# A change to a kernel

A Trainium2 kernel in raw Bass. Each change is traced through the code before it is run; then its result is given, and at the end why.

## The inputs

From the reference program:

~~~python
D_MODEL = 1024
BATCH = 1
SEQ = 256
DEPTH = 2
CONV_WIDTH = 512
CONV_HEADS = 8
CONV_HEAD_DIM = CONV_WIDTH // CONV_HEADS
CONV_K = 3
GMLP_WIDTH = 512
GMLP_HEADS = 4
GMLP_HEAD_DIM = GMLP_WIDTH // GMLP_HEADS
CHUNK = 128
MIX_WIDTH = CONV_WIDTH + GMLP_WIDTH
IN_PROJ_WIDTH = 3 * CONV_WIDTH + 2 * GMLP_WIDTH
D_FF_DENSE = 2816
N_EXPERTS = 8
TOP_K = 2
D_FF_EXPERT = 3584
N_DENSE = (DEPTH + 1) // 2
N_MOE = DEPTH // 2
ALPHA = (2 * DEPTH) ** 0.25
BETA = (8 * DEPTH) ** -0.25
LN_EPS = 1e-5
RMS_EPS = 1e-6
kernel_name = "hybrid_conv_sgu_moe_deepnorm"
_drawn_inputs = setup_inputs
def setup_inputs(seed: int = 0) -> dict:
    key = jax.random.key(seed)
    ks = jax.random.split(key, 24)
    n = jax.random.normal
    f32 = jnp.float32
    return {
        "x": n(ks[0], (BATCH, SEQ, D_MODEL), f32),
        "w_in": n(ks[1], (DEPTH, D_MODEL, IN_PROJ_WIDTH), f32) * D_MODEL ** -0.5,
        "conv_w": n(ks[2], (DEPTH, CONV_K, CONV_WIDTH), f32) * CONV_K ** -0.5,
        "v_g": 1.0 + 0.01 * n(ks[3], (DEPTH, GMLP_WIDTH), f32),
        "v_b": 0.01 * n(ks[4], (DEPTH, GMLP_WIDTH), f32),
        "w_s": n(ks[5], (DEPTH, GMLP_HEADS, CHUNK, CHUNK), f32) * CHUNK ** -0.5,
        "b_s": 1.0 + 0.01 * n(ks[6], (DEPTH, GMLP_HEADS, CHUNK), f32),
        "out_g": 1.0 + 0.01 * n(ks[7], (DEPTH, MIX_WIDTH), f32),
        "w_out": n(ks[8], (DEPTH, MIX_WIDTH, D_MODEL), f32) * (BETA * MIX_WIDTH ** -0.5),
        "ln1_g": 1.0 + 0.01 * n(ks[9], (DEPTH, D_MODEL), f32),
        "ln1_b": 0.01 * n(ks[10], (DEPTH, D_MODEL), f32),
        "ln2_g": 1.0 + 0.01 * n(ks[11], (DEPTH, D_MODEL), f32),
        "ln2_b": 0.01 * n(ks[12], (DEPTH, D_MODEL), f32),
        "w_gate": n(ks[13], (N_DENSE, D_MODEL, D_FF_DENSE), f32) * D_MODEL ** -0.5,
        "w_up": n(ks[14], (N_DENSE, D_MODEL, D_FF_DENSE), f32) * D_MODEL ** -0.5,
        "w_down": n(ks[15], (N_DENSE, D_FF_DENSE, D_MODEL), f32) * (BETA * D_FF_DENSE ** -0.5),
        "w_router": n(ks[16], (N_MOE, D_MODEL, N_EXPERTS), f32) * D_MODEL ** -0.5,
        "we_gate": n(ks[17], (N_MOE, N_EXPERTS, D_MODEL, D_FF_EXPERT), f32) * D_MODEL ** -0.5,
        "we_up": n(ks[18], (N_MOE, N_EXPERTS, D_MODEL, D_FF_EXPERT), f32) * D_MODEL ** -0.5,
        "we_down": n(ks[19], (N_MOE, N_EXPERTS, D_FF_EXPERT, D_MODEL), f32) * (BETA * D_FF_EXPERT ** -0.5),
    }
def setup_inputs(seed=0):
    import zlib
    import numpy as np
    out = dict(_drawn_inputs(seed))
    spreads = {}
    factors = {'v_g': 8.0,
     'v_b': 8.0,
     'b_s': 8.0,
     'out_g': 8.0,
     'ln1_g': 3.076,
     'ln1_b': 2.963,
     'ln2_g': 3.458,
     'ln2_b': 3.134}
    for name, (base, spread) in spreads.items():
        noise = np.random.default_rng([zlib.crc32(name.encode()), seed]).standard_normal(out[name].shape)
        drawn = base * np.exp(spread * noise) if base else spread * noise
        out[name] = __import__('jax').numpy.asarray(drawn.astype(out[name].dtype))
    for name, factor in factors.items():
        out[name] = (out[name] * factor).astype(out[name].dtype)
    return out
~~~

## The kernel

This version passes the check below. Parts that the changes do not touch are left out, as marked.

~~~python
import concourse.bass as bass
from concourse import mybir
from contextlib import ExitStack
P = 128
BANK = 512
DEPTH = 2
ALPHA = (2 * DEPTH) ** 0.25
LN_EPS = 1e-5
RMS_EPS = 1e-6
TINY = 2.0 ** -126
TOP_K = 2
def hybrid_trunk_kernel(nc, x_in, w_in, conv_w, v_g, v_b, w_s, b_s, out_g, w_out, ln1_g, ln1_b, ln2_g, ln2_b,
# ... lines 13 to 20 left out
    _, TOK, D = x_in.shape
    NT = TOK // P
    KD = D // P
    CW = conv_w.shape[2]
    TAPS = conv_w.shape[1]
    CB = CW // P
# ... lines 27 to 34 left out
    PARTS = 4
    HALF = 2 * P
    COL = 512
    MIX = 2 * 5 + 4
    GROUPS = FF_D // HALF
# ... lines 40 to 43 left out
    DENSE_AT = MIX
    MIX1_AT = DENSE_AT + 3 * GROUPS
# ... lines 46 to 59 left out
    with ctx:
        def sb(name, shape, dt=f32):
            return ctx.enter_context(nc.sbuf_tensor(name, shape, dt))
        def sem(name):
            return ctx.enter_context(nc.semaphore(name))
        raw = sb("raw", [P, RING, PIECE])
        w_hi = sb("w_hi", [P, PARTS, PIECE], f32r)
        w_lo = sb("w_lo", [P, PARTS, PIECE], f32r)
        x = sb("x", [P, NT, D])
        t_both = sb("t_both", [P, 2 * KD * TOK], f32r)
        a_hi = sb("a_hi", [P, KD * TOK], f32r)
        a_lo = sb("a_lo", [P, KD * TOK], f32r)
        pick = sb("pick", [P, NT, 2, P], f32r)
        ln_rows = sb("ln_rows", [P, 2, D])
# ... lines 74 to 80 stand in the diff
        chan_rows = sb("chan_rows", [N_CHAN, P])
        chan = sb("chan", [P, 64])
        wr = sb("wr", [P, KD, E])
        slot_iota = sb("slot_iota", [P, TOK])
        margin = sb("margin", [P, E, E])
        mask = sb("mask", [P, NT, E], f32r)
        small = sb("small", [P, 208])
# ... lines 88 to 91 left out
        with ExitStack() as mixers:
            def early(name, shape):
                return mixers.enter_context(nc.sbuf_tensor(name, shape, f32))
# ... lines 95 to 104 left out
        more_rows = sb("more_rows", [P, D])
        slot_rows = nc.dram_tensor("slot_rows", [(E - 1) * P, D], f32, kind="Internal").ap()
        token_rows = nc.dram_tensor("token_rows", [TOK, D], f32, kind="Internal").ap()
        v = work[:, 0:1024].rearrange("p (n c) -> p n c", n=NT)
        gmlp_sq = work[:, 0:1024].rearrange("p (c t) -> p c t", c=CB)
        cg = work[:, 1024:2048].rearrange("p (c t) -> p c t", c=CB)
# ... lines 111 to 117 stand in the diff
        ws_raw = y_work[:, 0:1024].rearrange("p (l s) -> p l s", s=P)
        silu_buf = y_work[:, 0:1024].rearrange("p (i c t) -> p i c t", i=2, c=2)
        h_buf = y_work[:, 1024:2048].rearrange("p (i c t) -> p i c t", i=2, c=2)
        silu_e = y_work[:, 0:1024].rearrange("p (i f) -> p i f", i=2)
# ... lines 122 to 128 left out
        squared = work[:, 3088:4112]
        before_whole, ones_whole = work[:, 3088:3216], work[:, 3216:3344]
        ids_whole = work[:, 3344:3344 + 2 * NT].rearrange("p (n i) -> p n i", n=NT)
        centred = y_work[:, :].rearrange("p (n d) -> p n d", n=NT)
# ... lines 133 to 143 left out
        stats = small[:, 0:12]
        mv = [small[:, 12:14], small[:, 14:16]]
        var_eps = small[:, 16:20]
# ... lines 147 to 149 left out
        eps_ln = small[:, 26:27]
        row_sums = small[:, 182:186]
        neg_mean = small[:, 186:188]
        squares = small[:, 188:190]
# ... lines 154 to 179 left out
        accp = ctx.enter_context(nc.psum_tensor("accp", [P, 4, BANK], f32))
        turn = ctx.enter_context(nc.psum_tensor("turn", [P, 4, BANK], f32))
# ... lines 182 to 187 left out
        slot_filled = [sem(f"slot_filled{i}") for i in range(RING)]
        rows_copied, h_turned = sem("rows_copied"), sem("h_turned")
        vrows_reloaded, ln_reloaded = sem("vrows_reloaded"), sem("ln_reloaded")
        hi_done, split_done, piece_used = sem("hi_done"), sem("split_done"), sem("piece_used")
        x_loaded = [[sem(f"x_loaded{n}{half}") for half in range(2)] for n in range(NT)]
        first_filled = [sem(f"first_filled{c}") for c in range(len(FIRST))]
        first_hi, first_split, v0_done = sem("first_hi"), sem("first_split"), sem("v0_done")
        ws_loaded, chan_loaded, vrows_loaded, bs_loaded, ln_loaded, wr_loaded = (
            sem(n) for n in ("ws_loaded", "chan_loaded", "vrows_loaded", "bs_loaded", "ln_loaded",
                             "wr_loaded"))
        ident_zero, ident_ready, consts_ready, before_ones, ws_masked, mean_conv_ready = (
            sem(n) for n in ("ident_zero", "ident_ready", "consts_ready", "before_ones", "ws_masked",
                             "mean_conv_ready"))
        x_transposed, ws_transposed, chan_transposed = sem("x_transposed"), sem("ws_transposed"), sem("chan_transposed")
        wsT_ready, chan_ready, xT_hi_ready, xT_ready = (
            sem(n) for n in ("wsT_ready", "chan_ready", "xT_hi_ready", "xT_ready"))
# ... lines 204 to 211 stand in the diff
            sem(n) for n in ("conv_mean", "gmlp_mean", "rms_log", "rms_ready", "y_normed", "y_hi_ready", "y_ready"))
        sum_done, ln_var, ln_rstd, ln_norm = (sem(n) for n in ("sum_done", "ln_var", "ln_rstd", "ln_norm"))
        centred_ready, rows_copied_dve = sem("centred_ready"), sem("rows_copied_dve")
        router_consts, consts_rounded, bias_summed, bias_spread, bias_ready, pos_kept = (
            sem(n) for n in ("router_consts", "consts_rounded", "bias_summed", "bias_spread", "bias_ready", "pos_kept"))
        silu_ready, h_whole, h_hi_ready, h_ready = (sem(n) for n in ("silu_ready", "h_whole", "h_hi_ready", "h_ready"))
        logits_done, gap_ready, gap_exp, mask_ready, pos_done, counts_ready, pick_ready, x_hi_ready, x_lo_ready = (
            sem(n) for n in ("logits_done", "gap_ready", "gap_exp", "mask_ready", "pos_done", "counts_ready",
                             "pick_ready", "x_hi_ready", "x_lo_ready"))
        gathered, xg_hi_ready, xg_lo_ready, xg_turned, xg_rounded, xg_done = (
            sem(n) for n in ("gathered", "xg_hi_ready", "xg_lo_ready", "xg_turned", "xg_rounded", "xg_done"))
        tokens_written, tokens_summed, tokens_known, tokens_loaded = (
            sem(n) for n in ("tokens_written", "tokens_summed", "tokens_known", "tokens_loaded"))
        slots_written, slots_read = sem("slots_written"), sem("slots_read")
        e_silu, e_h, e_hT, e_hT_hi, e_hT_lo, ys_kept, ys_written, scattered, acc_added = (
            sem(n) for n in ("e_silu", "e_h", "e_hT", "e_hT_hi", "e_hT_lo", "ys_kept", "ys_written", "scattered",
                             "acc_added"))
        rows_chosen, rows_loaded = sem("rows_chosen"), [sem(f"rows_loaded{k}") for k in range(TOP_K)]
        over_loaded, over_hi, over_split, over_used, over_pick, over_gathered, over_xg = (
            sem(n) for n in ("over_loaded", "over_hi", "over_split", "over_used", "over_pick", "over_gathered",
                             "over_xg"))
        over_silu, over_h, over_hT, over_hT_hi, over_hT_lo, over_ys_hi, over_ys, over_scattered, over_added = (
            sem(n) for n in ("over_silu", "over_h", "over_hT", "over_hT_hi", "over_hT_lo", "over_ys_hi", "over_ys",
                             "over_scattered", "over_added"))
        half_summed, last_ys_hi, last_ys = sem("half_summed"), sem("last_ys_hi"), sem("last_ys")
        row_mean, row_squares, out_scaled, out_ready = (
            sem(n) for n in ("row_mean", "row_squares", "out_scaled", "out_ready"))
        over_sums = sem("over_sums")
        out_written, dve_step = sem("out_written"), sem("dve_step")
# ... lines 241 to 247 left out
        def transposed(build, n, half=1):
            return 2 * (NT * build + n) + half + 1
# ... lines 250 to 268 left out
        def _(sp):
# ... lines 270 to 290 left out
            def small_inputs(i):
# ... lines 292 to 298 left out
                if i == 4:
                    for j, a in enumerate((ln1_g, ln1_b)):
                        sp.dma_start(ln_rows[:, j, :], a[0].partition_broadcast(P)).then_inc(ln_loaded, 16)
# ... lines 302 to 348 left out
        def _(pool):
            nc.gpsimd.memset(ident[:], 0.0).then_inc(ident_zero, 1)
            pool.wait_ge(ident_zero, 1)
            nc.gpsimd.affine_select(out=ident[:], in_=ident[:], compare_op=ALU.not_equal, fill=1.0, base=0,
                                    pattern=[[-1, P]], channel_multiplier=1).then_inc(ident_ready, 1)
# ... lines 354 to 360 stand in the diff
                nc.gpsimd.memset(ones_whole, 1.0)
                nc.gpsimd.iota(slot_iota[:], pattern=[[1, TOK]], base=0, channel_multiplier=0,
                               allow_small_or_imprecise_dtypes=True)
# ... lines 364 to 377 left out
            def layer_norm(number, following):
                for n in range(NT):
                    power(ln_var, ln_rstd, 2 + n, NT * number + n + 1)
                pool.wait_ge(ln_norm, transposed(number, 1, 1))
                for i, a in enumerate(following):
                    pool.dma_start(ln_rows[:, i, :], a.partition_broadcast(P)).then_inc(ln_reloaded, 16)
# ... lines 384 to 424 left out
        def _(act):
# ... lines 426 to 432 left out
            def split_hi(p):
                act.wait_ge(slot_filled[p % RING], 16 * fills(p))
                if p >= PARTS:
                    act.wait_ge(piece_used, upto(p - PARTS))
                nc.scalar.copy(w_hi[:, p % PARTS, :], raw[:, p % RING, :]).then_inc(hi_done, 1)
            def splits(first, last):
                for p in range(first, last + 1):
                    split_hi(p)
            def used(p):
                act.wait_ge(piece_used, upto(p))
            def round_xT(build, n, half, source):
                nc.scalar.copy(xT_hi[:, 4 * half:4 * half + 4, n * P:(n + 1) * P], source).then_inc(xT_hi_ready, 1)
            def round_tile(build, n):
                for half in range(2):
                    act.wait_ge(x_transposed, transposed(build, n, half))
                    round_xT(build, n, half, turn[:, 2 * n + half, :].rearrange("p (k t) -> p k t", t=P))
            def first_parts(p):
                for c, (piece, k0, k1) in enumerate(FIRST):
                    if piece == p:
# ... lines 452 to 457 stand in the diff
                first_parts(n)
            splits(2, 3)
            for l in range(DEPTH):
                at = l * MIX1_AT
# ... lines 462 to 468 left out
                for i in range(2):
# ... lines 470 to 472 left out
                    split_hi(at + 6 + i)
                splits(at + 8, at + 10)
                for i in range(2):
                    act.wait_ge(y_conv_raw, 2 * l + i + 1)
                    nc.scalar.activation(conv_sq[:, 2 * i:2 * i + 2, :], y[:, 2 * i:2 * i + 2, :],
# ... lines 478 to 484 stand in the diff
                def roots(group, mean_sem, means, buf):
                    for i in range(2):
                        act.wait_ge(mean_sem, 2 * l + i + 1)
                        nc.scalar.activation(buf[:, 2 * i:2 * i + 2, :], means[:, 2 * i:2 * i + 2, :],
                                             ACT.Ln, bias=eps_rms).then_inc(rms_log, 1)
                    for i in range(2):
                        act.wait_ge(rms_log, 4 * l + 2 * group + i + 1)
                        nc.scalar.activation(buf[:, 2 * i:2 * i + 2, :], buf[:, 2 * i:2 * i + 2, :], ACT.Exp,
                                             scale=-0.5).then_inc(rms_ready, 1)
                def round_y(group, i):
                    act.wait_ge(y_normed, 4 * l + 2 * group + i + 1)
                    c = CB * group + 2 * i
                    nc.scalar.copy(y_hi[:, c:c + 2, :], y[:, c:c + 2, :]).then_inc(y_hi_ready, 1)
                if l == 0:
                    act.wait_ge(consts_ready, 1)
# ... lines 500 to 503 left out
                for i in range(2):
                    used(at + 8 + i)
                    nc.scalar.activation(y[:, CB + 2 * i:CB + 2 * i + 2, :], turn_half[:, 2 * i:2 * i + 2, :],
                                         ACT.Gelu).then_inc(u_gelu, 1)
                    if i == 0:
                        split_hi(at + 12)
# ... lines 510 to 524 stand in the diff
                    for j in range(GROUPS):
                        p = DENSE_AT + 3 * j + 3
                        if j == 0:
                            used(dense_up(0))
                            nc.scalar.activation(silu_buf[:, 0], accp[:, 0:2, 0:HALF], ACT.Silu).then_inc(silu_ready, 1)
                            split_hi(p + 1)
                            act.wait_ge(h_turned, 1)
                            nc.scalar.copy(h_hi[:, 0], accp[:, 2, :].rearrange("p (b t) -> p b t", b=2)).then_inc(
# ... lines 533 to 536 left out
                        nc.scalar.copy(gate_rest, turn[:, 0:2, HALF:BANK]).then_inc(gate_copied, 1)
# ... lines 538 to 540 left out
                        if j < GROUPS - 1:
                            used(dense_up(j))
                            nc.scalar.copy(up_rest, turn[:, 2:4, HALF:BANK]).then_inc(up_copied, 1)
                            split_hi(p + 1)
# ... lines 545 to 564 stand in the diff
                                   turn[:, 2 * n + half, :].rearrange("p (k t) -> p k t", t=P)).then_inc(rows_copied, 1)
                if n:
                    split_hi(MOE_AT + 2)
                act.wait_ge(ln_norm, transposed(2, n, 1))
                nc.scalar.copy(x_hi[:, n, :], x[:, n, :]).then_inc(x_hi_ready, 1)
            split_hi(MOE_AT + 3)
            nc.scalar.preload_act_table(ACT.Exp)
            for b in range(4):
                act.wait_ge(gathered, b + 1)
                nc.scalar.copy(first_hi_tokens[:, 2 * b:2 * b + 2], pairs_hi[:, 2 * b:2 * b + 2]).then_inc(xg_hi_ready, 1)
# ... lines 575 to 577 left out
            def silu_step(i):
                used(step_at(i) + 1)
                nc.scalar.activation(silu_e[:, i % 2, :], turn[:, 2 * (i % 2), :], ACT.Silu).then_inc(e_silu, 1)
            def round_h(i):
                act.wait_ge(e_hT, i + 1)
                nc.scalar.copy(hT_hi[:], accp[:, 2, :]).then_inc(e_hT_hi, 1)
            def round_last_h():
                act.wait_ge(e_hT, N_STEPS)
                for half in range(2):
# ... lines 587 to 590 left out
                    nc.scalar.copy(hT_hi[:, cols], accp[:, 2, cols]).then_inc(e_hT_hi, 1)
            def keep_ys(e):
# ... lines 593 to 595 left out
                nc.scalar.copy(ys_rows[:], y_sum).then_inc(ys_kept, 1)
            def copy_pick():
                act.wait_ge(slots_written, 1)
                nc.scalar.copy(pickT[:, 1, :], accp[:, 3, TOK:2 * TOK]).then_inc(slots_read, 1)
            def round_tokens(e, half):
                act.wait_ge(xg_turned, half_of(e, half) + 1)
                nc.scalar.copy(xg_hi[e % 2][:, 4 * half:4 * half + 4, :], misc_tokens).then_inc(xg_rounded, 1)
# ... lines 603 to 640 left out
            def overflow(e):
# ... lines 642 to 656 left out
                for s in range(STEPS):
# ... lines 658 to 663 left out
                    nc.scalar.activation(silu_e[:, 0, :], turn[:, 0, :], ACT.Silu).then_inc(over_silu, 1)
                    act.wait_ge(over_hT, e * STEPS + (s + 1))
                    nc.scalar.copy(hT_hi[:], accp[:, 2, :]).then_inc(over_hT_hi, 1)
# ... lines 667 to 670 left out
                nc.scalar.copy(ys_hi[:], y_sum).then_inc(over_ys_hi, 1)
# ... lines 672 to 683 left out
        def _(dve):
            steps = [0]
            def step(ins):
                steps[0] += 1
                ins.then_inc(dve_step, 1)
                dve.wait_ge(dve_step, steps[0])
            def rest_of(out, whole, hi):
                return nc.vector.tensor_tensor(out, whole, hi.bitcast(f32), ALU.subtract)
            def split_lo(p):
                dve.wait_ge(hi_done, p - 1)
                rest_of(w_lo[:, p % PARTS, :], raw[:, p % RING, :], w_hi[:, p % PARTS, :]).then_inc(split_done, 1)
            def splits(first, last):
                for p in range(first, last + 1):
                    split_lo(p)
            def used(p):
                dve.wait_ge(piece_used, upto(p))
# ... lines 700 to 704 left out
            def rest_of_tile(build, n):
                for half in range(2):
                    rest_of_xT(build, n, half, turn[:, 2 * n + half, :].rearrange("p (k t) -> p k t", t=P))
            def statistics(rows_ap, n, at, width, eps, var_sem):
                for i in range(width // 512):
                    last = nc.vector.bn_stats(stats[:, 6 * i:6 * i + 6], rows_ap[:, i * 512:(i + 1) * 512])
                step(last)
                variance(n, at, width // 512, eps, var_sem)
# ... lines 713 to 781 stand in the diff
            def choose(e):
                for n in range(NT):
                    last = nc.vector.tensor_scalar(pick[:, n, e % 2, :], slot_iota[:, 0:P], slot_of[:, n, e:e + 1],
                                                   None, ALU.is_equal)
                last.then_inc(pick_ready, 1)
            step(nc.vector.memset(mean_conv[:].bitcast(f32), 0.0))
# ... lines 788 to 791 left out
            def first_part(c):
                p, k0, k1 = FIRST[c]
                dve.wait_ge(first_hi, c + 1)
                part = slice(k0 * HALF, k1 * HALF)
                rest_of(w_lo[:, p, part], raw[:, p, part], w_hi[:, p, part]).then_inc(first_split, 1)
# ... lines 797 to 805 left out
            for l in range(DEPTH):
# ... lines 807 to 809 left out
                for n in range(NT):
# ... lines 811 to 817 left out
                    nc.vector.tensor_tensor(v[:, n, :], v[:, n, :], v_rows[:, 1, :], ALU.add).then_inc(v_ready, 1)
# ... lines 819 to 824 left out
                for i in range(2):
# ... lines 826 to 828 left out
                    nc.vector.tensor_tensor(q[:, 2 * i:2 * i + 2, 2:], turn_half[:, 2 * i:2 * i + 2, :],
                                            cg[:, 2 * i:2 * i + 2, :], ALU.mult).then_inc(q_ready, 1)
# ... lines 831 to 837 left out
                for k in range(1, TAPS):
# ... lines 839 to 842 left out
                    step(last)
                split_lo(at + 9)
                for i in range(2):
                    used(at + 6 + i)
                    nc.vector.tensor_tensor(y[:, 2 * i:2 * i + 2, :], turn_half[:, 4 + 2 * i:6 + 2 * i, :],
                                            conv[:, 2 * i:2 * i + 2, :], ALU.mult).then_inc(y_conv_raw, 1)
# ... lines 849 to 856 stand in the diff
                    for i in range(2):
                        dve.wait_ge(rms_ready, 4 * l + 2 * group + i + 1)
                        for c in (2 * i, 2 * i + 1):
                            last = nc.vector.scalar_tensor_tensor(out=y[:, c0 + c, :], in0=y[:, c0 + c, :],
                                                                  scalar=out_g_col(l, c0 + c), in1=buf[:, c, :],
                                                                  op0=ALU.mult, op1=ALU.mult)
                        last.then_inc(y_normed, 1)
                def rest_of_y(group, i):
                    dve.wait_ge(y_hi_ready, 4 * l + 2 * group + i + 1)
                    c = CB * group + 2 * i
                    rest_of(y_lo[:, c:c + 2, :], y[:, c:c + 2, :], y_hi[:, c:c + 2, :]).then_inc(y_ready, 1)
# ... lines 868 to 878 left out
                rest_of_y(0, 1)
                dve.wait_ge(zb_ready, l + 1)
                for i in range(2):
# ... lines 882 to 893 stand in the diff
                    layer_norm(0, at + 13)
                    splits(DENSE_AT + 2, DENSE_AT + 3)
                    dve.wait_ge(router_consts, 1)
# ... lines 897 to 903 left out
                    nc.vector.tensor_reduce(bias_part, bias_terms.rearrange("p k e -> p e k"), X,
                                            ALU.add).then_inc(bias_summed, 1)
                    for j in range(GROUPS):
                        p = DENSE_AT + 3 * j + 3
                        if j:
                            dve.wait_ge(gate_copied, j)
                            nc.vector.tensor_tensor(silu_buf[:, j % 2], turn[:, 0:2, 0:HALF], gate_rest,
                                                    ALU.add).then_inc(gate_summed, 1)
                            split_lo(p)
                        if j == 0:
                            dve.wait_ge(silu_ready, 1)
                            used(dense_up(0))
                            nc.vector.tensor_tensor(h_buf[:, 0], accp[:, 0:2, HALF:BANK], silu_buf[:, 0],
                                                    ALU.mult).then_inc(h_whole, 1)
                        elif j < GROUPS - 1:
                            dve.wait_ge(up_copied, j)
                            nc.vector.tensor_tensor(h_buf[:, j % 2], turn[:, 2:4, 0:HALF], up_rest,
                                                    ALU.add).then_inc(up_summed, 1)
                            dve.wait_ge(silu_ready, j + 1)
                            dve.wait_ge(up_summed, j)
                            nc.vector.tensor_tensor(h_buf[:, j % 2], h_buf[:, j % 2], silu_buf[:, j % 2],
                                                    ALU.mult).then_inc(h_whole, 1)
                        else:
                            dve.wait_ge(silu_ready, j + 1)
                            used(dense_up(j))
                            nc.vector.tensor_tensor(h_buf[:, j % 2], turn_half[:, 4:6, :], silu_buf[:, j % 2],
                                                    ALU.mult).then_inc(h_whole, 1)
# ... lines 931 to 937 left out
                        rest_of(h_lo[:, j % 2], whole, h_hi[:, j % 2]).then_inc(h_ready, 1)
                        if j < GROUPS - 1:
                            split_lo(p + 2)
# ... lines 941 to 953 stand in the diff
            finish_tile(1)
            def low_rows(n, cols):
                dve.wait_ge(x_hi_ready, n + 1)
                rest_of(x_lo[:, n, cols], x[:, n, cols], x_hi[:, n, cols]).then_inc(x_lo_ready, 1)
# ... lines 958 to 983 left out
            nc.vector.scalar_tensor_tensor(out=slot_of[:, :, 0:E], in0=pos, scalar=1000.0, in1=chosen, op0=ALU.add,
                                           op1=ALU.mult).then_inc(pos_kept, 1)
# ... lines 986 to 999 left out
            nc.vector.tensor_reduce(gap, tmp_e, X, ALU.add).then_inc(gap_ready, 1)
# ... lines 1001 to 1076 left out
            def finish_experts(means):
                dve.wait_ge(acc_added, added(ALL_ROWS))
                def rest_of_sums(c):
                    cols = LAST[c]
                    dve.wait_ge(last_ys_hi, c + 1)
                    rest_of(ys_lo[:, cols], last_sum(cols), ys_hi[:, cols]).then_inc(last_ys, 1)
                def add_last(c, n, sums):
                    cols = LAST[c]
                    dve.wait_ge(scattered, NT * c + n + 1)
                    nc.vector.scalar_tensor_tensor(out=x[:, n, cols], in0=last_bank(n, cols),
                                                   scalar=combine[:, n, E - 1:E], in1=x[:, n, cols], op0=ALU.mult,
                                                   op1=ALU.add, accum_out=sums).then_inc(acc_added, 1)
# ... lines 1089 to 1098 left out
                for n in range(NT):
                    add_last(2, n, row_sums[:, 2 * n + 1:2 * n + 2])
                    if means:
                        dve.wait_ge(acc_added, added(ALL_ROWS + 2 * NT + n + 1))
                        negative_mean(n)
            def finish_rows():
# ... lines 1105 to 1111 stand in the diff
                    dve.wait_ge(out_scaled, n + 1)
                    dve.wait_ge(ln_rstd, NT * 3 + n + 1)
                    nc.vector.scalar_tensor_tensor(out=x[:, n, cols], in0=centred[:, n, cols],
                                                   scalar=rstd[:, 2 + n:3 + n], in1=ln_rows[:, 1, cols],
                                                   op0=ALU.mult, op1=ALU.add).then_inc(out_ready, 1)
            def overflow(e):
# ... lines 1118 to 1121 left out
                def rest_of_piece(j):
                    dve.wait_ge(over_hi, over_piece(e, j))
                    rest_of(w_lo[:, j % PARTS, :], raw[:, j % 2, :], w_hi[:, j % PARTS, :]).then_inc(over_split, 1)
                for s in range(STEPS):
# ... lines 1126 to 1129 left out
                    nc.vector.tensor_tensor(h_e[:, 0, :], turn[:, 1, :], silu_e[:, 0, :], ALU.mult).then_inc(over_h, 1)
                    dve.wait_ge(over_hT_hi, e * STEPS + (s + 1))
                    rest_of(hT_lo[:], accp[:, 2, :], hT_hi[:]).then_inc(over_hT_lo, 1)
# ... lines 1133 to 1135 left out
                rest_of(ys_lo[:], y_sum, ys_hi[:]).then_inc(over_ys, 1)
                for j, (n, half) in enumerate(SCATTER):
                    cols = slice(half * BANK, (half + 1) * BANK)
                    dve.wait_ge(over_scattered, e * 4 + (j + 1))
                    nc.vector.scalar_tensor_tensor(out=x[:, n, cols], in0=turn[:, j, :],
                                                   scalar=combine[:, n, ds(e, 1)], in1=x[:, n, cols], op0=ALU.mult,
                                                   op1=ALU.add).then_inc(over_added, 1)
# ... lines 1143 to 1148 left out
            with dve.Else():
# ... lines 1150 to 1153 left out
                for n in range(NT):
                    for c in range(2):
                        nc.vector.tensor_reduce(row_sums[:, 2 * n + c:2 * n + c + 1],
                                                x[:, n, c * BANK:(c + 1) * BANK], X, ALU.add).then_inc(over_sums, 1)
# ... lines 1158 to 1161 left out
        def _(pe):
# ... lines 1163 to 1169 left out
            def product(to, left, right, start, stop, **group):
                (lh, ll), (rh, rl) = left, right
                nc.tensor.matmul(to, lh, rh, start=start, stop=False, **group)
                nc.tensor.matmul(to, lh, rl, start=False, stop=False, **group)
                return nc.tensor.matmul(to, ll, rh, start=False, stop=stop, **group)
            def transpose_x(build, n):
                for half in range(2):
                    if build == 0:
                        pe.wait_ge(x_loaded[n][half], 16)
                    elif build < 3:
                        pe.wait_ge(ln_norm, transposed(build - 1, n, half))
                    else:
                        pe.wait_ge(centred_ready, 2 * n + half + 1)
                    rows = centred if build == 3 else x
                    for k in range(4):
                        cols = slice((4 * half + k) * P, (4 * half + k + 1) * P)
                        last = nc.tensor.transpose(turn[:, 2 * n + half, k * P:(k + 1) * P], rows[:, n, cols], ident[:])
                    last.then_inc(x_transposed, 1)
                    if build == 3 and n:
                        keep_clock(1, 0)
            def tile_products(p, build, to, first_done=None):
# ... lines 1191 to 1269 left out
            def rows_product(n, half, wd, left, first, last_one, between=None):
                cols = slice(half * BANK, (half + 1) * BANK)
                for j in range(2):
                    if j and between is not None:
                        between()
                    last = product(accp[:, 2 * n + half, :], [a[:, j, n * P:(n + 1) * P] for a in left],
                                   [a[:, j, cols] for a in wd], first and j == 0, last_one and j == 1)
                return last
            def two_rows(p, left, first, between=None):
# ... lines 1279 to 1287 stand in the diff
                    for i, (p, left, ready) in enumerate(pieces):
                        if n == 0:
                            pe.wait_ge(*ready)
                        wd = split_rows(p)
                        for half in range(2):
                            turn_tile = (lambda: transpose_x(build, 0)) if n and i and half else None
                            last = rows_product(n, half, wd, left, False, i == 1, turn_tile)
                            if i and not (n and half):
                                last.then_inc(sum_done, 1)
# ... lines 1297 to 1313 left out
            for l in range(DEPTH):
# ... lines 1315 to 1335 left out
                two_blocks(at + 8, turn_half[:, 0:2, :])
                if l == 0:
                    pe.wait_ge(consts_ready, 1)
# ... lines 1339 to 1347 stand in the diff
                    pe.wait_ge(wsT_ready, 1)
                for h in range(HEADS):
                    for n in range(NT):
                        last = nc.tensor.matmul(acc_half[:, CB + h, n * P:(n + 1) * P], v[:, n, h * P:(h + 1) * P],
                                                wsT[:, l * HEADS + h, :], start=True, stop=True)
                last.then_inc(z_done, 1)
                two_blocks(at + 9, turn_half[:, 2:4, :])
# ... lines 1355 to 1362 stand in the diff
                for i in range(2):
                    pe.wait_ge(y_ready, 4 * l + i + 1)
                    two_rows(at + 10 + i, y_blocks(i), i == 0, None if i else gmlp_means)
# ... lines 1366 to 1581 left out
            def overflow(e):
# ... lines 1583 to 1587 left out
                for s in range(STEPS):
# ... lines 1589 to 1595 left out
                    for half in range(2):
                        pe.wait_ge(over_split, over_piece(e, 6 * s + 4 + half))
                        part = (6 * s + 4 + half) % PARTS
# ... lines 1599 to 1625 left out
~~~

## The check

Each version is built for the chip and then run in the instruction-level simulator with its race detector on. The run must end, and the outputs must be finite and agree with the reference within bounds. A version can fail by a data race, a semaphore race, a deadlock, NaN or inf, wrong values, a read of memory that it has not written, or a refusal by the build. The simulator fills memory that was never written with NaN and refuses most reads of bytes that still belong to an earlier tile. The race detector takes semaphore waits and drains, with what follows from them, as order. Queue order serves between TensorE's matmuls and transposes, except in the row-tile case below; on another engine it does not order a compute instruction's write after an earlier compute instruction's read, whatever the distance. It also counts as data races, when nothing orders them, two engines on one PSUM bank and 32-partition quadrant, reads included; two matmuls from different row tiles of one tiling mode into one bank and quadrant; and two Pool instructions in which different Q7 cores both read or both write the same 16 partitions, the cores being counted from each operand's start partition. A wait on an engine's compute instruction covers its earlier compute instructions. Most reads of SBUF or PSUM bytes last written under another tensor's name are refused, padding included.

## Change 1, to the kernel above

~~~diff
--- before.py
+++ after.py
@@ -74,7 +74,7 @@
         y_work = sb("y_work", [P, KD * TOK])
         ident = sb("ident", [P, P])
         mean_conv = sb("mean_conv", [P, P], f32r)
-        mean_gmlp = sb("mean_gmlp", [P, P])
+        mean_gmlp = sb("mean_gmlp", [P, P], f32r)
         before = sb("before", [P, P], f32r)
         ones = sb("ones", [P, P], f32r)
         N_CHAN = DEPTH * (TAPS * CB + KD) + KD
@@ -111,7 +111,7 @@
         conv = cg
         q = work[:, 2048:3080].rearrange("p (c t) -> p c t", c=CB)
         conv_sq = work[:, 2048:3072].rearrange("p (c t) -> p c t", c=CB)
-        conv_sq_hi, conv_sq_lo = (a[:, CB * TOK:].rearrange("p (c t) -> p c t", c=CB) for a in (a_hi, a_lo))
+        sq_hi, sq_lo = (a[:, CB * TOK:].rearrange("p (c t) -> p c t", c=CB) for a in (a_hi, a_lo))
         zb = work[:, 3088:4112].rearrange("p (h n t) -> p h n t", h=HEADS, n=NT)
         zb2 = work[:, 3088:4112].rearrange("p (c t) -> p c t", c=CB)
         y = y_work[:, :].rearrange("p (c t) -> p c t", c=KD)
@@ -204,8 +204,9 @@
         z_done, v_gelu, v_var, v_rstd, v_ready, cg_ready, q_ready, zb_ready, y_conv_raw = (
             sem(n) for n in ("z_done", "v_gelu", "v_var", "v_rstd", "v_ready", "cg_ready", "q_ready", "zb_ready",
                              "y_conv_raw"))
-        u_gelu, y_gmlp_raw, conv_square, conv_square_hi, conv_squared, gmlp_squared = (
-            sem(n) for n in ("u_gelu", "y_gmlp_raw", "conv_square", "conv_square_hi", "conv_squared", "gmlp_squared"))
+        u_gelu, y_gmlp_raw, conv_square, conv_square_hi, conv_squared, gmlp_square, gmlp_square_hi, gmlp_squared = (
+            sem(n) for n in ("u_gelu", "y_gmlp_raw", "conv_square", "conv_square_hi", "conv_squared", "gmlp_square",
+                             "gmlp_square_hi", "gmlp_squared"))
         gate_copied, gate_summed, up_copied, up_summed = (
             sem(n) for n in ("gate_copied", "gate_summed", "up_copied", "up_summed"))
         conv_mean, gmlp_mean, rms_log, rms_ready, y_normed, y_hi_ready, y_ready = (
@@ -354,7 +355,7 @@
             nc.gpsimd.memset(neg_half, -0.5)
             nc.gpsimd.memset(eps_rms, RMS_EPS)
             nc.gpsimd.memset(eps_ln, LN_EPS)
-            nc.gpsimd.memset(mean_gmlp[:], 1.0 / P).then_inc(consts_ready, 1)
+            nc.gpsimd.memset(mean_gmlp[:].bitcast(f32), 1.0 / P).then_inc(consts_ready, 1)
             pool.wait_ge(consts_ready, 1)
             def router_constants():
                 nc.gpsimd.memset(before_whole, 1.0)
@@ -452,6 +453,14 @@
                         act.wait_ge(first_filled[c], 16)
                         part = slice(k0 * HALF, k1 * HALF)
                         nc.scalar.copy(w_hi[:, p, part], raw[:, p, part]).then_inc(first_hi, 1)
+            def row_variance(number, n, to=squared):
+                i = NT * number + n + 1
+                act.wait_ge(row_mean, i)
+                nc.scalar.activation(to, x[:, n, :], ACT.Square, bias=neg_mean[:, n:n + 1],
+                                     accum_out=squares[:, n:n + 1]).then_inc(row_squares, 1)
+                act.wait_ge(row_squares, i)
+                nc.scalar.activation(var_eps[:, 2 + n:3 + n], squares[:, n:n + 1], ACT.Identity, bias=eps_ln,
+                                     scale=1.0 / D).then_inc(ln_var, 1)
             nc.scalar.preload_act_table(ACT.Gelu)
             for n in range(NT):
                 round_tile(0, n)
@@ -478,7 +487,7 @@
                                          ACT.Square).then_inc(conv_square, 1)
                 for i in range(2):
                     act.wait_ge(conv_square, 2 * l + i + 1)
-                    nc.scalar.copy(conv_sq_hi[:, 2 * i:2 * i + 2, :],
+                    nc.scalar.copy(sq_hi[:, 2 * i:2 * i + 2, :],
                                    conv_sq[:, 2 * i:2 * i + 2, :]).then_inc(conv_square_hi, 1)
                 split_hi(at + 11)
                 nc.scalar.preload_act_table(ACT.Ln)
@@ -510,15 +519,17 @@
                 for i in range(2):
                     act.wait_ge(y_gmlp_raw, 2 * l + i + 1)
                     nc.scalar.activation(gmlp_sq[:, 2 * i:2 * i + 2, :], y[:, CB + 2 * i:CB + 2 * i + 2, :],
-                                         ACT.Square).then_inc(gmlp_squared, 1)
+                                         ACT.Square).then_inc(gmlp_square, 1)
+                split_hi(at + 13)
                 nc.scalar.preload_act_table(ACT.Ln)
                 roots(1, gmlp_mean, turn_half[:, 4:8, :], zb2)
                 round_y(1, 0)
                 round_y(1, 1)
-                split_hi(at + 13)
                 splits(at + 14, at + 15)
                 if l == 0:
+                    row_variance(0, 0)
                     round_tile(1, 0)
+                    row_variance(0, 1)
                     splits(DENSE_AT + 2, DENSE_AT + 3)
                     round_tile(1, 1)
                     nc.scalar.preload_act_table(ACT.Silu)
@@ -545,20 +556,14 @@
                         act.wait_ge(h_whole, j + 1)
                         nc.scalar.copy(h_hi[:, j % 2], h_buf[:, j % 2]).then_inc(h_hi_ready, 1)
                         split_hi(p + 2 if j < GROUPS - 1 else p + 1)
+                    row_variance(1, 0)
                     round_tile(2, 0)
+                    row_variance(1, 1)
                     splits(MIX1_AT + 2, MIX1_AT + 3)
                     round_tile(2, 1)
                     nc.scalar.preload_act_table(ACT.Gelu)
-            def row_variance(number, n, to):
-                i = NT * (number - 2) + n + 1
-                act.wait_ge(row_mean, i)
-                nc.scalar.activation(to, x[:, n, :], ACT.Square, bias=neg_mean[:, n:n + 1],
-                                     accum_out=squares[:, n:n + 1]).then_inc(row_squares, 1)
-                act.wait_ge(row_squares, i)
-                nc.scalar.activation(var_eps[:, 2 + n:3 + n], squares[:, n:n + 1], ACT.Identity, bias=eps_ln,
-                                     scale=1.0 / D).then_inc(ln_var, 1)
             for n in range(NT):
-                row_variance(2, n, squared)
+                row_variance(2, n)
                 for half in range(n, 2):
                     act.wait_ge(x_transposed, transposed(3, n, half))
                     nc.scalar.copy(xT[:, 4 * half:4 * half + 4, n * P:(n + 1) * P],
@@ -713,69 +718,55 @@
             def variance(n, at, parts, eps, var_sem):
                 step(nc.vector.bn_aggr(mv[n], stats[:, 0:6 * parts]))
                 nc.vector.tensor_scalar_add(var_eps[:, at:at + 1], mv[n][:, 1:2], eps).then_inc(var_sem, 1)
+            def negative_mean(n):
+                nc.vector.tensor_scalar(neg_mean[:, n:n + 1], row_sums[:, 2 * n:2 * n + 1],
+                                        row_sums[:, 2 * n + 1:2 * n + 2], -1.0 / D, ALU.add, ALU.mult).then_inc(row_mean, 1)
+            def add_part(number, n, half, last_piece):
+                if n and half:
+                    used(last_piece)
+                else:
+                    dve.wait_ge(sum_done, 3 * number + 2 * n + half + 1)
+                if number:
+                    dve.wait_ge(ln_norm, transposed(number - 1, n, half))
+                cols = slice(half * BANK, (half + 1) * BANK)
+                step(nc.vector.scalar_tensor_tensor(out=x[:, n, cols], in0=x[:, n, cols], scalar=ALPHA,
+                                                    in1=accp[:, 2 * n + half, :], op0=ALU.mult, op1=ALU.add,
+                                                    accum_out=row_sums[:, 2 * n + half:2 * n + half + 1]))
+            def centre(number, n):
+                dve.wait_ge(row_mean, NT * number + n + 1)
+                for half in range(2):
+                    cols = slice(half * BANK, (half + 1) * BANK)
+                    nc.vector.scalar_tensor_tensor(out=centred[:, n, cols], in0=x[:, n, cols],
+                                                   scalar=neg_mean[:, n:n + 1], in1=ln_rows[:, 0, cols],
+                                                   op0=ALU.add, op1=ALU.mult).then_inc(centred_ready, 1)
             def layer_norm(number, last_piece):
-                def sums(n, half):
-                    if n and half:
-                        used(last_piece)
-                    else:
-                        dve.wait_ge(sum_done, 3 * number + 2 * n + half + 1)
-                    if number:
-                        dve.wait_ge(ln_norm, transposed(number - 1, n, half))
-                    cols = slice(half * BANK, (half + 1) * BANK)
-                    step(nc.vector.scalar_tensor_tensor(out=x[:, n, cols], in0=x[:, n, cols], scalar=ALPHA,
-                                                        in1=accp[:, 2 * n + half, :], op0=ALU.mult, op1=ALU.add))
-                    return nc.vector.bn_stats(stats[:, 6 * half:6 * half + 6], x[:, n, cols])
-                def normalise(n):
-                    for half in range(2):
-                        cols = slice(half * BANK, (half + 1) * BANK)
-                        last = nc.vector.scalar_tensor_tensor(out=x[:, n, cols], in0=x[:, n, cols],
-                                                              scalar=mv[n][:, 0:1], in1=ln_rows[:, 0, cols],
-                                                              op0=ALU.subtract, op1=ALU.mult)
-                    step(last)
+                def scale(n):
                     dve.wait_ge(ln_rstd, NT * number + n + 1)
                     for half in range(2):
+                        dve.wait_ge(centred_ready, 2 * (NT * number + n) + half + 1)
                         cols = slice(half * BANK, (half + 1) * BANK)
-                        nc.vector.scalar_tensor_tensor(out=x[:, n, cols], in0=x[:, n, cols],
+                        nc.vector.scalar_tensor_tensor(out=x[:, n, cols], in0=centred[:, n, cols],
                                                        scalar=rstd[:, 2 + n:3 + n], in1=ln_rows[:, 1, cols],
                                                        op0=ALU.mult, op1=ALU.add).then_inc(ln_norm, 1)
                 def rest_of_half(half):
                     rest_of_xT(number + 1, 0, half, turn[:, half, :].rearrange("p (k t) -> p k t", t=P))
                 dve.wait_ge(*((ln_reloaded, 32 * number) if number else (ln_loaded, 32)))
-                sums(0, 0)
-                step(sums(0, 1))
-                variance(0, 2, 2, LN_EPS, ln_var)
-                normalise(0)
-                sums(1, 0)
+                add_part(number, 0, 0, last_piece)
+                add_part(number, 0, 1, last_piece)
+                negative_mean(0)
+                centre(number, 0)
+                scale(0)
+                add_part(number, 1, 0, last_piece)
+                add_part(number, 1, 1, last_piece)
+                negative_mean(1)
                 rest_of_half(0)
-                step(sums(1, 1))
-                variance(1, 3, 2, LN_EPS, ln_var)
+                centre(number, 1)
                 rest_of_half(1)
-                normalise(1)
+                scale(1)
                 split_lo(last_piece + 2)
                 rest_of_tile(number + 1, 1)
-            def negative_mean(n):
-                nc.vector.tensor_scalar(neg_mean[:, n:n + 1], row_sums[:, 2 * n:2 * n + 1],
-                                        row_sums[:, 2 * n + 1:2 * n + 2], -1.0 / D, ALU.add, ALU.mult).then_inc(row_mean, 1)
-            def router_sum(n, half):
-                if n and half:
-                    used(MIX1_AT + 13)
-                else:
-                    dve.wait_ge(sum_done, 3 * 2 + 2 * n + half + 1)
-                dve.wait_ge(ln_norm, transposed(1, n, half))
-                cols = slice(half * BANK, (half + 1) * BANK)
-                step(nc.vector.scalar_tensor_tensor(out=x[:, n, cols], in0=x[:, n, cols], scalar=ALPHA,
-                                                    in1=accp[:, 2 * n + half, :], op0=ALU.mult, op1=ALU.add,
-                                                    accum_out=row_sums[:, 2 * n + half:2 * n + half + 1]))
-            def centre(n):
-                negative_mean(n)
-                dve.wait_ge(row_mean, n + 1)
-                for half in range(2):
-                    cols = slice(half * BANK, (half + 1) * BANK)
-                    nc.vector.scalar_tensor_tensor(out=centred[:, n, cols], in0=x[:, n, cols],
-                                                   scalar=neg_mean[:, n:n + 1], in1=ln_rows[:, 0, cols],
-                                                   op0=ALU.add, op1=ALU.mult).then_inc(centred_ready, 1)
             def finish_tile(n):
-                dve.wait_ge(centred_ready, 2 * n + 2)
+                dve.wait_ge(centred_ready, 2 * (NT * 2 + n) + 2)
                 dve.wait_ge(ln_rstd, NT * 2 + n + 1)
                 nc.vector.scalar_tensor_tensor(out=x[:, n, :], in0=centred[:, n, :], scalar=rstd[:, 2 + n:3 + n],
                                                in1=ln_rows[:, 1, :], op0=ALU.mult, op1=ALU.add).then_inc(ln_norm, 2)
@@ -849,8 +840,8 @@
                 split_lo(at + 10)
                 for i in range(2):
                     dve.wait_ge(conv_square_hi, 2 * l + i + 1)
-                    rest_of(conv_sq_lo[:, 2 * i:2 * i + 2, :], conv_sq[:, 2 * i:2 * i + 2, :],
-                            conv_sq_hi[:, 2 * i:2 * i + 2, :]).then_inc(conv_squared, 1)
+                    rest_of(sq_lo[:, 2 * i:2 * i + 2, :], conv_sq[:, 2 * i:2 * i + 2, :],
+                            sq_hi[:, 2 * i:2 * i + 2, :]).then_inc(conv_squared, 1)
                 split_lo(at + 11)
                 def over_rms(group, buf):
                     c0 = CB * group
@@ -882,12 +873,19 @@
                     dve.wait_ge(u_gelu, 2 * l + i + 1)
                     nc.vector.tensor_tensor(y[:, CB + 2 * i:CB + 2 * i + 2, :], y[:, CB + 2 * i:CB + 2 * i + 2, :],
                                             zb2[:, 2 * i:2 * i + 2, :], ALU.mult).then_inc(y_gmlp_raw, 1)
-                split_lo(at + 12)
-                dve.wait_ge(y_gmlp_raw, 2 * l + 2)
+                    dve.wait_ge(y_gmlp_raw, 2 * l + i + 1)
+                    nc.vector.tensor_tensor(sq_hi[:, 2 * i:2 * i + 2, :], y[:, CB + 2 * i:CB + 2 * i + 2, :],
+                                            y[:, CB + 2 * i:CB + 2 * i + 2, :], ALU.mult).then_inc(gmlp_square_hi, 1)
+                for i in range(2):
+                    dve.wait_ge(gmlp_square, 2 * l + i + 1)
+                    dve.wait_ge(gmlp_square_hi, 2 * l + i + 1)
+                    rest_of(sq_lo[:, 2 * i:2 * i + 2, :], gmlp_sq[:, 2 * i:2 * i + 2, :],
+                            sq_hi[:, 2 * i:2 * i + 2, :]).then_inc(gmlp_squared, 1)
+                splits(at + 12, at + 13)
                 over_rms(1, zb2)
                 rest_of_y(1, 0)
                 rest_of_y(1, 1)
-                splits(at + 13, at + 14)
+                split_lo(at + 14)
                 if l:
                     split_lo(at + 15)
                 else:
@@ -941,13 +939,15 @@
                     layer_norm(1, MIX1_AT - 1)
                     splits(MIX1_AT + 2, MIX1_AT + 3)
             dve.wait_ge(ln_reloaded, 32 * 2)
-            router_sum(0, 0)
-            router_sum(0, 1)
-            centre(0)
-            router_sum(1, 0)
+            add_part(2, 0, 0, MIX1_AT + 13)
+            add_part(2, 0, 1, MIX1_AT + 13)
+            negative_mean(0)
+            centre(2, 0)
+            add_part(2, 1, 0, MIX1_AT + 13)
             finish_tile(0)
-            router_sum(1, 1)
-            centre(1)
+            add_part(2, 1, 1, MIX1_AT + 13)
+            negative_mean(1)
+            centre(2, 1)
             dve.wait_ge(x_transposed, transposed(3, 1, 0))
             nc.vector.tensor_copy(xT[:, 0:4, P:2 * P],
                                   turn[:, 2, :].rearrange("p (k t) -> p k t", t=P)).then_inc(rows_copied_dve, 1)
@@ -1105,7 +1105,7 @@
                 dve.wait_ge(ln_reloaded, 32 * 3)
                 dve.wait_ge(e_hT, N_STEPS)
                 for n in range(NT):
-                    dve.wait_ge(row_mean, NT + n + 1)
+                    dve.wait_ge(row_mean, NT * 3 + n + 1)
                     nc.vector.scalar_tensor_tensor(out=centred[:, n, :], in0=x[:, n, :], scalar=neg_mean[:, n:n + 1],
                                                    in1=ln_rows[:, 0, :], op0=ALU.add, op1=ALU.mult).then_inc(out_scaled, 1)
                 for n, cols in ((0, slice(0, D)), (1, slice(0, BANK)), (1, slice(BANK, D))):
@@ -1279,9 +1279,9 @@
                 wd = split_rows(p)
                 for n in range(NT):
                     for half in range(2):
+                        if between and n and half:
+                            between()
                         last = rows_product(n, half, wd, left, first, False)
-                    if between and n == 0:
-                        between()
                 last.then_inc(piece_used, 1)
             def last_rows(pieces, build):
                 for n in range(NT):
@@ -1339,9 +1339,9 @@
                     pe.wait_ge(mean_conv_ready, 1)
                 for b in range(2):
                     pe.wait_ge(conv_squared, 2 * l + b + 1)
-                    for part in (conv_sq_hi, conv_sq_lo):
+                    for part in (sq_hi, sq_lo):
                         last = nc.tensor.matmul(accp[:, b, :], mean_conv[:], part[:, 2 * b:2 * b + 2, :].rearrange(
-                            "p c t -> p (c t)"), start=(part is conv_sq_hi), stop=(part is conv_sq_lo))
+                            "p c t -> p (c t)"), start=(part is sq_hi), stop=(part is sq_lo))
                     last.then_inc(conv_mean, 1)
                 pe.wait_ge(v_ready, NT * (l + 1))
                 if l == 0:
@@ -1355,8 +1355,10 @@
                 def gmlp_means():
                     for b in range(2):
                         pe.wait_ge(gmlp_squared, 2 * l + b + 1)
-                        nc.tensor.matmul(turn[:, 2 + b, :], mean_gmlp[:], gmlp_sq[:, 2 * b:2 * b + 2, :].rearrange(
-                            "p c t -> p (c t)"), start=True, stop=True).then_inc(gmlp_mean, 1)
+                        for part in (sq_hi, sq_lo):
+                            last = nc.tensor.matmul(turn[:, 2 + b, :], mean_gmlp[:], part[:, 2 * b:2 * b + 2, :].rearrange(
+                                "p c t -> p (c t)"), start=(part is sq_hi), stop=(part is sq_lo))
+                        last.then_inc(gmlp_mean, 1)
                 pe.wait_ge(zb_ready, l + 1)
                 def y_blocks(i):
                     return y_hi[:, 2 * i:2 * i + 2, :], y_lo[:, 2 * i:2 * i + 2, :]
~~~

### Trace

1. The hunks in order:
 - `mean_gmlp` becomes f32r; its memset goes through `.bitcast(f32)`.
 - `conv_sq_hi/lo` are renamed `sq_hi/sq_lo` (upper halves of `a_hi`, `a_lo`).
 - Semaphores `gmlp_square` and `gmlp_square_hi` are new.
 - Act: `row_variance` moves up, indexes by `NT * number`, and is called for numbers 0 and 1, writing `squared` (work 3088:4112), `squares` and `var_eps`.
 - Act: the gmlp squares increment `gmlp_square`; `split_hi(at + 13)` moves earlier.
 - DVE: `add_part`, `centre` and `negative_mean` serve all three norms; `centred` (y_work), `row_mean` and `centred_ready` are now used by norms 0 and 1 too.
 - DVE: the gmlp squares are split into `sq_hi`, `sq_lo`; `splits(at + 12, at + 13)`.
 - DVE: the final tile waits `row_mean` at `NT * 3 + n + 1`; `finish_tile` waits `centred_ready` at `2 * (NT * 2 + n) + 2`.
 - PE: `between()` moves to n=1, half=1; `gmlp_means` uses two matmuls per bank.

2. `mean_gmlp`: Pool writes 1/128 through an f32 view of the same tensor. A power of two is exact under f32r rounding, and `mean_conv` is cleared through the same kind of view. PE's `pe.wait_ge(consts_ready, 1)` stands before its first read. Closed.

3. Gmlp squares. DVE multiplies y and increments `y_gmlp_raw`, waits for it, then writes `sq_hi` and increments `gmlp_square_hi`. For l=0 the waits are 1 and 2, for l=1 they are 3 and 4. Act's `gmlp_square` counts the same. `rest_of` into `sq_lo` waits for both. Could `sq_hi` still be in use by the conv means? PE increments `conv_mean` after those matmuls; Act's `roots(0, ...)` waits on it, then `rms_ready` leads to DVE's `y_normed`, which precedes these writes. Closed by that chain. The square computed on DVE and on Act may differ slightly, but `sq_lo` takes up the difference.

4. `gmlp_means`: banks `turn[:, 2 + b, :]`, start on `sq_hi`, stop on `sq_lo`, both f32r, 512 columns each. It waits `gmlp_squared` at 2l+b+1, after both parts exist. Moving `between()` from after n=0 to before the last quarter only changes PE issue order: the means need nothing from the last `rows_product`, and `piece_used` is posted after it in either form. DVE's `splits(at + 12, at + 13)` precedes `over_rms(1)`; piece at+13 needs `hi_done`, which Act's moved `split_hi(at + 13)` posts before `roots`, and its slot's release needs piece at+9, which PE used in `two_blocks(at + 9, ...)` before the rows. No cycle.

5. `squared` in norms 0 and 1. It overlays `zb2`, last read by DVE in `over_rms(1)`. Act's `round_y` waits `y_normed`, so the write at norm 0 follows. Between n=0 and n=1 Act waits `row_squares`. It also overlays `before_whole` and `ones_whole`, which Pool's router constants write. The place where Pool calls `router_constants` is among the left-out lines, so this stays unresolved.

6. x within a norm. Act reads `x[:, n, :]` for the Square; DVE's `scale` overwrites it. DVE waits `ln_rstd`, which Pool posts after `ln_var`, which Act posts after waiting `row_squares`. Closed. `add_part` is wrapped in `step`, so `row_sums` is complete before `negative_mean`, and `centre` waits `row_mean`.

7. `row_mean` counts: norm 0 gives 1, 2; norm 1 gives 3, 4; norm 2 gives 5, 6; the final one gives 7, 8. Act waits NT*number+n+1 and `finish_rows` waits NT*3+n+1, that is 7 and 8. They agree.

8. `centred_ready` counts. `centre` increments it once per half, so norm 0 brings it to 1..4, norm 1 to 5..8, norm 2 to 9..12. Before the change only norm 2 used it, giving 1..4. DVE's consumers are rebased: `scale` waits `2 * (NT * number + n) + half + 1`, and `finish_tile` waits 2*(4+n)+2, that is 10 and 12. Is there another consumer? PE's `transpose_x` has `pe.wait_ge(centred_ready, 2 * n + half + 1)` in its `else` branch for build 3. No hunk touches that line. It still waits for 1, 2, 3, 4.

9. Run build 3 by hand. Norm 1 must finish before layer 1's `last_rows`, since its `ln_norm` gates the build-2 transposes. So `centred_ready` is already 8 when PE reaches `last_rows` of layer 1. There, at n=1, i=1, half=1, `between` calls `transpose_x(build, 0)`. Half 0 waits for 1, which is met at 8 and passes at once. PE then issues `nc.tensor.transpose(turn[:, 0, ...], centred[:, 0, cols], ident[:])`, reading y_work 0:512, then half 1 reads 512:1024.

10. Does anything else order this read after DVE's write? DVE's `centre(2, 0)` writes those columns only after `add_part(2, 0, 0, ...)` and `add_part(2, 0, 1, ...)`, which wait `sum_done` 7 and 8, then `row_mean` 5. PE posts those two `sum_done` increments for tile 0 just before, then runs n=1 products whose readiness waits were made at n=0 only. No printed PE wait between names a norm-2 DVE result, and the `centred_ready` wait is the only one in the build-3 branch. In the other direction, DVE waits on nothing PE posts after the transposes before `centre(2, 0)`. The read and the write are therefore unordered both ways. Tile 1 waits for 3 and 4 and has the same defect.

11. Would it surface as NaN or unwritten memory? y_work holds finite layer-1 y values under the same tensor name, so an early read returns stale finite data. The router's transposed rows would then be wrong as well, but that shows only at the output comparison. A wait for 1 against a count of 8 is met unambiguously, so it is not a semaphore race, and nothing blocks.

12. Other reuse of y_work: norm 0's `centred` overwrites y after `sum_done`, behind PE's use of `y_hi` and `y_lo`, whose producers read y; norm 1's overwrites `silu_buf` and `h_buf` behind `h_ready` and `sum_done`. Both close.

13. Ranking: PE's unrebased wait on `centred_ready` is certain on every schedule, leaving DVE's norm-2 write of `centred` and PE's transposing read unordered. Wrong values would follow from the same cause but come second. The router constants' overlap remains unseen. The forecast is a data race.

Verdict before the run: it fails with a data race (chance of passing: 3 in 100).

### Result

The version failed with a data race.

~~~text
RaceCondition: Single-core race (core 0)
WRITE(y_work) without proper synchronization with prior op READ(y_work) which is PE instruction #2174, but this WRITE is only synchronized with PE instructions through #2152.
Prior Instruction I-7719 :  PE Matmult wait:S[centred_ready]>=1 out=[dt.float32@turn_set:[[2048, 128], [1, 128]]] in=[dt.float32@ident_set:[[128, 128], [1, 128]], dt.float32@y_work_set:[[2048, 128], [1, 128]]] start_tensor_calc=True stop_tensor_calc=True is_transpose=True tile_size=(128, 128) tile_position=(0, 0) 
Current Instruction I-3849 : DVE TensorScalarPtr wait:S[row_mean]>=5 out=[dt.float32@y_work_set:[[2048, 128], [1, 512]]] in=[dt.float32@x_set:[[2048, 128], [1, 512]], dt.float32@small_set+186:[[208, 128], [1, 1]], dt.float32@ln_rows_set:[[2048, 128], [1, 512]]] op0=AluOpType.add reverse0=False op1=AluOpType.mult reverse1=False apply_transpose=False is_tensor_scalar_addr=False is_scalar_tensor_tensor=True is_tensor_tensor_scan=False negate_second_output=False  update:S[centred_ready]++1
~~~

## Trying a fix

Steps 8 to 10 found it: PE's I-7719 waits `centred_ready`>=1 and reads `y_work`, while DVE's I-3849, behind `row_mean`>=5, covers PE only through #2152, not #2174. The build-3 wait must count both earlier norms, giving 9 to 12; `finish_tile` already does.

~~~diff
--- before.py
+++ after.py
@@ -1180,5 +1180,5 @@
                         pe.wait_ge(ln_norm, transposed(build - 1, n, half))
                     else:
-                        pe.wait_ge(centred_ready, 2 * n + half + 1)
+                        pe.wait_ge(centred_ready, 2 * (NT * (build - 1) + n) + half + 1)
                     rows = centred if build == 3 else x
                     for k in range(4):
~~~

For build 3 the wait becomes 9, 10, 11 and 12, one for each half that `centre(2, n)` writes, so every transpose follows its data. A deadlock is unlikely: `centre(2, 0)` needs `sum_done` 7 and 8, both posted before PE reaches tile 0's transposes. The remaining risk is a later fault in the final norm, whose Act calls are left out, or the unseen place of `router_constants`; norms 0 and 1 apparently ran clean. Chance of passing: 88 in 100.

The patched version passed the check.

The run passed, so the check finds no race, deadlock or wrong value left in the whole patched version; it was not run on a chip, and no hunk was tested alone. The patch cures the fault: the order it adds is the one the data needs, and no part of the change is given up. Each half still has its own threshold, so the per-half overlap stays. In the printed code no other wait on `centred_ready` was left at its old threshold. The forecast's doubts about the final norm's Act calls and `router_constants` were guesses at left-out lines.

## Why change 1 failed

The rule that decides it is in the code and the message: a wait whose count earlier increments have already reached does not order what follows it after a later increment. Before the change only norm 2 posted `centred_ready`, so the same wait in `transpose_x` followed the right half. A chip would be harmed too: the Trainium skill's architecture page says that engines synchronize only through semaphores, so PE may transpose old `y_work` contents.

The trace in hindsight. The forecast was right. Steps 8 to 10 decided it, and they hold: the running counts, the build-3 wait left as it was, and the absence of any other order between the transposes and `centre(2, 0)`.

Step 5 was left open because the place where `router_constants` is called is not printed. The patched version keeps that code and passes, which closes the doubt for the check. The wrong values that step 13 ranked second were not shown: the run stopped at the race.

To carry over. When a change makes a semaphore's producer run in earlier phases too, list every wait on that semaphore on every engine, including waits in functions the diff does not touch, and recompute each threshold against the new running count.
